# A change to a kernel

A Trainium2 kernel in raw Bass. Each change is traced through the code before it is run; then its result is given, and at the end why.

## The inputs

From the reference program:

~~~python
D_MODEL = 1024
BATCH = 1
SEQ = 256
DEPTH = 1
SSD_INNER = D_MODEL
SSD_HEAD_DIM = 64
SSD_HEADS = SSD_INNER // SSD_HEAD_DIM
SSD_GROUPS = 4
SSD_STATE = 128
SSD_CHUNK = 128
SSD_CONV = 4
SSD_BC = SSD_GROUPS * SSD_STATE
SSD_CONV_CH = SSD_INNER + 2 * SSD_BC
DT_MIN = 0.001
DT_MAX = 0.1
ATT_HEAD_DIM = 64
ATT_HEADS = D_MODEL // 128
ATT_INNER = ATT_HEADS * ATT_HEAD_DIM
Q_BLOCK = 128
N_GROUPS = 4
EXPERTS_PER_GROUP = 4
N_EXPERTS = N_GROUPS * EXPERTS_PER_GROUP
TOP_K = 2
EXPERT_FF = D_MODEL // 2
IN_SIZES = (SSD_INNER, SSD_CONV_CH, SSD_HEADS, ATT_INNER, ATT_INNER, ATT_INNER, ATT_HEADS, D_MODEL, D_MODEL)
N_IN = sum(IN_SIZES)
N_MOD = 6
DEEPNORM_ALPHA = (2 * DEPTH) ** 0.25
DEEPNORM_BETA = (8 * DEPTH) ** -0.25
LN_EPS = 1e-5
DEPTH_2 = 2
HEAD_DIM = 64
ROPE_THETA = 10000.0
NORM_EPS = 1e-6
QUERY_BLOCK = 128
N_MEM = 256
SWA_HEADS = 8
SWA_KV_HEADS = 2
SWA_WINDOW = 128
NSA_HEADS = 8
NSA_KV_GROUPS = 2
NSA_CMP_BLOCK = 32
NSA_CMP_STRIDE = 16
NSA_SEL_BLOCK = 64
def setup_inputs(seed=0):
    out = dict(first_inputs(seed))
    for name, value in second_inputs(seed + 1).items():
        if name != "x":
            out[name + "_2"] = value
    return out
def setup_inputs(seed=0):
    import zlib
    import numpy as np
    out = dict(_drawn_inputs(seed))
    spreads = {}
    factors = {'b_mod': 3.553,
     'conv_b': 5.441,
     'd_skip': 3.688,
     'ssd_norm_w': 4.55,
     'b_router_group': 6.046,
     'b_router_expert': 8.0,
     'swa_sinks_2': 3.651,
     'nsa_pe_k_2': 8.0,
     'mla_q_norm_2': 3.851,
     'norm_xattn_2': 3.464}
    for name, (base, spread) in spreads.items():
        noise = np.random.default_rng([zlib.crc32(name.encode()), seed]).standard_normal(out[name].shape)
        drawn = base * np.exp(spread * noise) if base else spread * noise
        out[name] = jnp.asarray(drawn.astype(out[name].dtype))
    for name, factor in factors.items():
        out[name] = (out[name] * factor).astype(out[name].dtype)
    return out
~~~

## The kernel

This version passes the check below. Parts that the changes do not touch are left out, as marked.

~~~python
from contextlib import ExitStack
import numpy as np
import concourse.bass as bass
from concourse import mybir
F32 = mybir.dt.float32
I32 = mybir.dt.int32
ALU = mybir.AluOpType
ACT = mybir.ActivationFunctionType
AX_X = mybir.AxisListType.X
P = 128
SEQ = 256
TB = SEQ // P
D = 1024
KD = D // P
HALF = 512
# ... lines 16 to 23 left out
OFF_Z, OFF_XBC, OFF_DT, OFF_Q, OFF_K, OFF_V, OFF_F, OFF_GS, OFF_GA = (
    int(v) for v in np.cumsum([0, D, CONV_TILES * P, SSD_HEADS, 512, 512, 512, FOX_HEADS, D]))
N_GROUPS, PER_GROUP = 4, 4
# ... lines 27 to 32 stand in the diff
CMP_BLOCK, CMP_STRIDE = 32, 16
N_CMP = (SEQ - CMP_BLOCK) // CMP_STRIDE + 1
CMP = N_CMP + 1
MLA_Q, MLA_KV, MLA_QK, MLA_ROPE = 384, 256, 96, 32
XH, XD = 4, 128
D_FF = 2816
KFF = D_FF // P
# ... lines 40 to 42 left out
IN_AT = [C_AQ, C_AK, C_BQ, C_KC, C_KW, (C_KW + C_G) // 2, C_G]
SLOTS = 3
SLOT = KD * HALF
# ... lines 46 to 54 stand in the diff
        uses = self.uses[self.part]
        assert name not in uses, name
        uses.append(name)
        return self.start[self.part] + rnd * self.per[self.part] + len(uses) - 1
    def end(self, rounds):
        n = len(self.uses[self.part])
        assert rounds == 1 or n == self.per[self.part], (self.part, n, self.per[self.part])
        self.total += rounds * n
    def nth(self, part, name, rnd=0):
        return self.start[part] + rnd * self.per[part] + self.uses[part].index(name) + 1
class Steps:
    def __init__(self, eng, sem):
        self.eng, self.sem, self.base, self.n, self.rnd, self.per = eng, sem, 0, 0, 0, 0
    def begin(self, rnd, per):
        self.n, self.rnd, self.per = 0, rnd, per
    def done(self, ins):
        ins.then_inc(self.sem, 1)
        self.n += 1
    def settle(self):
        self.eng.wait_ge(self.sem, self.base + self.rnd * self.per + self.n)
    def end(self, rounds=1):
        assert rounds == 1 or self.n == self.per, (self.n, self.per)
        self.base += rounds * self.n
        self.n, self.rnd, self.per = 0, 0, 0
class Named:
    def __init__(self, sem, **parts):
        self.sem, self.parts, self.start, total = sem, {}, {}, 0
        for part, (rounds, names) in parts.items():
            self.parts[part], self.start[part] = names, total
            total += rounds * len(names)
        self.total = total
    def at(self, part, name, rnd=0):
        names = self.parts[part]
        return self.start[part] + rnd * len(names) + names.index(name) + 1
# ... lines 89 to 95 stand in the diff
                + [f"gu{i}" for i in range(KFF // 2)] + [f"fd{i}" for i in range(6)])
FOX_STEPS = [("fox", pp, qb) for pp in range(2) for qb in range(TB)]
# ... lines 98 to 109 left out
ROUND = float(1.5 * 2 ** 23)
TURN = (6.28125, float(np.float32(2 * np.pi - 6.28125) // 2 ** -21 * 2 ** -21))
TURN = (*TURN, float(np.float32(2 * np.pi - TURN[0] - TURN[1])))
# ... lines 113 to 120 stand in the diff
        per = [0] * SLOTS
        for j, name in enumerate(names):
            per[(at + j) % SLOTS] += 16 * PIECES.get(name, 1) * (name != "unused")
        seen = [0] * SLOTS
        for j, name in enumerate(names):
            s = (at + j) % SLOTS
            seen[s] += 16 * PIECES.get(name, 1) * (name != "unused")
            place[part, name] = (s, landed[s] + seen[s], per[s])
        landed = [a + rounds * b for a, b in zip(landed, per)]
# ... lines 130 to 136 stand in the diff
    with ExitStack() as ctx, nc.allow_non_contiguous_dma(reason="small vectors turned onto partitions"):
        def sb(name, shape, dt=F32):
            return ctx.enter_context(nc.sbuf_tensor(name, shape, dt))
        def sem(name):
            return ctx.enter_context(nc.semaphore(name))
        ring = sb("ring", [P, SLOTS, SLOT])
        x_rows = sb("x_rows", [P, TB, D])
        h_rows = sb("h_rows", [P, TB, D])
        h_t = sb("h_t", [P, KD, SEQ])
        ident = sb("ident", [P, P])
        tri = sb("tri", [P, SEQ])
# ... lines 148 to 168 left out
        route_b = sb("route_b", [P, N_GROUPS + N_EXPERTS])
        rt = sb("rt", [P, TB, N_GROUPS + N_EXPERTS])
        rt_s = sb("rt_s", [P, 24, TB, PER_GROUP])
# ... lines 172 to 177 stand in the diff
        var_in = sb("var_in", [P, TB])
        rstd = sb("rstd", [P, TB])
# ... lines 180 to 193 left out
        def view(at, *shape):
            n = int(np.prod(shape))
            assert at + n <= ARENA, (at, shape)
            v = arena[:, at:at + n]
            if len(shape) == 2:
                v = v.rearrange("p (a b) -> p a b", b=shape[1])
            elif len(shape) == 3:
                v = v.rearrange("p (a b c) -> p a b c", b=shape[1], c=shape[2])
            return v
        at = 0
        mod = view(at, 6, D)
        xs = view(at, TB, SSD_HEADS, SSD_P)
        at += 6 * D
# ... lines 207 to 215 stand in the diff
        conv_tanh = view(at, CONV_TILES, SEQ)
        decay = view(at, TB * SSD_GROUPS, SSD_R, P)
# ... lines 218 to 221 left out
        resid = view(at, TB, D)
# ... lines 223 to 239 left out
        at = 0
# ... lines 241 to 278 left out
        at = S_AT + 3072
# ... lines 280 to 283 left out
        def bank(name, first, n):
            ap = ctx.enter_context(nc.psum_tensor(f"ps_{name}", [P, n * HALF], F32))
            return Bank(ap, sem(f"{name}_full"), sem(f"{name}_free"))
        G0, G1 = bank("g0", 0, 1), bank("g1", 1, 1)
# ... lines 288 to 293 stand in the diff
        consts = sem("consts")
        stored = sem("stored")
# ... lines 296 to 299 left out
        sums_exp, forget_ready = sem("sums_exp"), sem("forget_ready")
        seg_exp, seg_cut, decay_ready = sem("seg_exp"), sem("seg_cut"), sem("decay_ready")
# ... lines 302 to 307 stand in the diff
        squares = Named(sem("squares"), first=(1, ["gy"]), layer=(LAYERS, norms), last=(1, ["out"]))
        var_ready = Named(sem("var_ready"), first=(1, ["h", "gy", "ln1", "h2"]), mid=(1, ["ln2"]), layer=(LAYERS, norms), last=(1, ["out"]))
        rstd_ready = Named(sem("rstd_ready"), first=(1, ["h", "gy", "ln1", "h2"]), mid=(1, ["ln2"]), layer=(LAYERS, norms), last=(1, ["out"]))
# ... lines 311 to 313 left out
        masked = Named(sem("scores_masked"), first=(1, [step_tag(s) for s in FOX_STEPS]), layer=(LAYERS, [step_tag(s) for s in LAYER_STEPS]))
        probs = Named(sem("probs_ready"), first=(1, [step_tag(s) for s in FOX_STEPS]), layer=(LAYERS, [step_tag(s) for s in LAYER_STEPS]))
# ... lines 316 to 319 left out
        dve_steps, act_steps, pool_steps = sem("vector_steps"), sem("scalar_steps"), sem("gpsimd_steps")
        used = {}
        def chunk(eng, part, name, rnd=0):
            slot, count, per = PLACE[part, name]
            eng.wait_ge(landed[slot], count + rnd * per)
            return ring[:, slot, :]
        def keys(w, k, n):
            return w[:, 0:k * n].rearrange("p (k n) -> p k n", n=n)
        block = ctx.enter_context(nc.Block())
        @block.tensor
        def _(pe):
            def claim(b, name, rnd=0):
                v = b.turn(name, rnd)
# ... lines 333 to 339 stand in the diff
                for n, b in BANKS.items():
                    b.end(rounds)
            def turned(part, tag, n, rnd=0):
# ... lines 343 to 377 left out
            def score_step(part, step, q, kk, rnd=0):
                kind, pp, qb = step
# ... lines 380 to 382 left out
                for i in range(4):
                    half, pr = divmod(i, 2)
# ... lines 385 to 440 left out
            pe.wait_ge(rows.sem, rows.at("first", "h"))
# ... lines 442 to 467 left out
            for r in range(4):
                tb, half = divmod(r, 2)
# ... lines 470 to 496 left out
            for c in range(TB):
# ... lines 498 to 504 left out
                ins.then_inc(PT.full, 1)
# ... lines 506 to 510 left out
            pe.wait_ge(rows.sem, rows.at("first", "gy"))
# ... lines 512 to 515 left out
            pe.wait_ge(rows.sem, rows.at("first", "mg"))
            turn_rows("mg", [lambda tb, k=k: gate_att[:, tb, k * P:(k + 1) * P] for k in range(KD)])
            turned("first", "mg", 4)
            for name in ["o0", "o1"]:
                product_rows("first", name, name, h_t, keys(chunk(pe, "first", name), KD, HALF), KD, 0, HALF)
            pe.wait_ge(rows.sem, rows.at("first", "h2"))
            turn_rows("h2", [lambda tb, k=k: h_rows[:, tb, k * P:(k + 1) * P] for k in range(KD)])
# ... lines 523 to 559 stand in the diff
                pe.wait_ge(in_layer, 16 * 11 + l * (16 * 11))
                pe.transpose(X.ap[:, 0:G_END], stage[0:G_END, :], ident[0:G_END, 0:G_END]).then_inc(X.full, 1)
                pe.wait_ge(rows.sem, rows.at("layer", "mix", l))
# ... lines 563 to 570 left out
                pe.wait_ge(rows.sem, rows.at("layer", "lat", l))
# ... lines 572 to 582 left out
                pe.wait_ge(rows.sem, rows.at("layer", "twice", l))
                turn_rows("nsc", [pair(kc_twice, 0, i) for i in range(4)], l)
                pe.wait_ge(rows.sem, rows.at("layer", "swa", l))
# ... lines 586 to 589 left out
                pe.wait_ge(rows.sem, rows.at("layer", "nsa", l))
# ... lines 591 to 595 left out
                pe.wait_ge(rows.sem, rows.at("layer", "blk", l))
# ... lines 597 to 602 left out
                pe.wait_ge(rows.sem, rows.at("layer", "hcv", l))
# ... lines 604 to 621 left out
                    pe.wait_ge(probs.sem, probs.at("layer", tag, l))
# ... lines 623 to 633 left out
                pe.wait_ge(rows.sem, rows.at("layer", "mk", l))
# ... lines 635 to 640 left out
                        pe.wait_ge(rows.sem, rows.at("layer", "ob", l))
# ... lines 642 to 646 left out
                pe.wait_ge(rows.sem, rows.at("layer", "merged", l))
# ... lines 648 to 651 left out
                pe.wait_ge(rows.sem, rows.at("layer", "mem", l))
# ... lines 653 to 656 left out
                pe.wait_ge(rows.sem, rows.at("layer", "xattn", l))
# ... lines 658 to 667 left out
                pe.wait_ge(rows.sem, rows.at("layer", "ffn", l))
# ... lines 669 to 674 left out
                for c in range(6):
                    w = keys(chunk(pe, "layer", f"fd{c}", l), KF, D)
                    for k in range(4 * c, min(4 * c + 4, KFF)):
                        if k % 2 == 0:
                            pe.wait_ge(G1.free, G1.nth("layer", f"gu{k // 2}", l))
# ... lines 680 to 691 left out
        def _(sync):
            last = [None] * SLOTS
# ... lines 694 to 702 stand in the diff
                    if name == "dtf":
                        return [cols(t["w_in"][0], OFF_DT, SSD_HEADS), cols(t["w_in"][0], OFF_F, FOX_HEADS)]
# ... lines 705 to 728 left out
            def load(part, name, rnd=0):
                slot, before = PLACE[part, name][0], last[PLACE[part, name][0]]
                if before:
                    where, use = used[before[0], before[1]]
                    if isinstance(where, Bank):
                        sync.wait_ge(where.full, where.nth(before[0], use, before[2]))
                    else:
                        sync.wait_ge(where, use(before[2]))
                pieces = sources(part, name, rnd)
                if name == "cmp":
                    dst = ring[:, slot, 0:2 * 16 * HD].rearrange("p (v j n) -> p v j n", v=2, j=16)
                    dsts = [dst[:, 0], dst[:, 1]]
                elif part == "layer" and name in PAIRED:
                    dst = ring[:, slot, :].rearrange("p (k r f d) -> p k f r d", k=KD, f=2, d=HD)
                    src = pieces[0].rearrange("p k (f r d) -> p k f r d", f=2, d=HD)
                    dsts, pieces = ([v[:, k, f] for k in range(KD) for f in range(2)] for v in (dst, src))
                else:
                    n = sum(s.shape[2] for s in pieces)
                    dst = ring[:, slot, 0:pieces[0].shape[1] * n].rearrange("p (k n) -> p k n", n=n)
                    at_n = np.cumsum([0] + [s.shape[2] for s in pieces])
                    dsts = [dst[:, :, int(at_n[j]):int(at_n[j + 1])] for j in range(len(pieces))]
                for d, s in zip(dsts, pieces):
                    sync.dma_start(d, s).then_inc(landed[slot], 16)
# ... lines 752 to 765 stand in the diff
            sync.wait_ge(out_ready, 1)
            sync.dma_start(out[0].rearrange("(b p) n -> p b n", p=P), h_rows[:, :, :]).then_inc(stored, 16)
            sync.wait_ge(stored, 16)
        @block.gpsimd
        def _(pool):
# ... lines 771 to 799 left out
            pool.sem_inc(consts, 1)
# ... lines 801 to 817 left out
        def _(act):
# ... lines 819 to 872 left out
            for i in range(4):
                take("first", f"xbc{i}", lambda j, i=i: xbc_pad[:, 4 * i + 2 * j:4 * i + 2 * j + 2, CONV_K - 1:])
                if i == 0:
                    act.wait_ge(sp_abs, 1)
                    act.activation(a_log_b[:, :], a_log_b[:, :], ACT.Exp)
                    act.activation(sp[:, 1], sp[:, 1], ACT.Exp, scale=-1.0).then_inc(sp_exp, 1)
# ... lines 879 to 886 left out
            for i in range(2):
                for tb, b in enumerate(G):
                    act.wait_ge(b.full, b.nth("first", f"z{i}"))
                    act.activation(z_silu[:, tb, i * HALF:(i + 1) * HALF], b.ap[:, :], ACT.Tanh, scale=0.5).then_inc(z_tanhed, 1)
# ... lines 891 to 896 left out
            act.wait_ge(X.free, X.nth("first", "sums"))
# ... lines 898 to 900 left out
            act.activation(b_rows[:, :, :], O.ap[:, :].rearrange("p (g n) -> p g n", n=SSD_N), ACT.Copy).then_inc(O.free, 1)
# ... lines 902 to 905 left out
            act.activation(states[:, :, :], S.ap[:, :].rearrange("p (g n) -> p g n", n=SSD_R * SSD_P), ACT.Copy).then_inc(S.free, 1)
# ... lines 907 to 911 left out
            copy_turned("first", "h2", 4, lambda r: h_t[:, 2 * r:2 * r + 2, :])
            act.wait_ge(route_in, 1)
# ... lines 914 to 923 stand in the diff
                    act.dma_start(stage[lo:lo + n, :], t[name][l].rearrange("(t p) -> t p", p=P)).then_inc(in_layer, 16)
                for lo, name in ((G_PEK, "nsa_pe_k_2"), (G_PEV, "nsa_pe_v_2")):
# ... lines 926 to 929 left out
                act.wait_ge(x_ready.sem, x_ready.start["layer"] + l)
# ... lines 931 to 936 left out
                act.wait_ge(var_ready.sem, var_ready.at("layer", "qn", l))
                square_rows("layer", "kvn", lambda tb: proj[:, tb, C_KV:C_KR], lambda tb: lat[:, tb, MLA_Q:], l)
                act.activation(branch_g[:, :, :], proj[:, :, C_BG:C_QA], ACT.Tanh, scale=0.5).then_inc(bg_tanhed, 1)
# ... lines 940 to 956 left out
                act.wait_ge(X.full, X.nth("layer", "cmph", l))
                act.activation(cmp_h[:, 0:2].rearrange("p v g n -> p (v g n)"), X.ap[0:HD, 0:4 * CMP], ACT.Tanh, scale=0.5).then_inc(cmp_tanhed, 1)
                for qb in range(TB):
                    tag = f"cmp0{qb}"
                    n = masked.parts["layer"].index(tag)
                    act.wait_ge(masked.sem, masked.at("layer", tag, l))
                    act.activation(scores[:, n % 2, 0, 0:P], scores[:, n % 2, 0, 0:P], ACT.Exp, scale=-1.0).then_inc(cmp_exp, 1)
# ... lines 964 to 995 left out
        def _(dve):
            st = Steps(dve, dve_steps)
            def over(v, n):
                return v.unsqueeze(2).broadcast_to([v.shape[0], v.shape[1], n])
            def across(v, n):
                return v.unsqueeze(1).broadcast_to([v.shape[0], n, v.shape[1]])
# ... lines 1002 to 1032 left out
            def mask_step(part, step, rnd=0):
                kind, pp, qb = step
                tag, nk = step_tag(step), keys_of(step)
                n = masked.parts[part].index(tag)
                scale = {"mla": MLA_QK, "x": XD}.get(kind, HD) ** -0.5
                s4 = S.ap[:, :].rearrange("p (i n) -> p i n", n=SEQ)[:, :, 0:nk]
                dst = scores[:, n % 2, :, 0:nk]
# ... lines 1040 to 1058 left out
            def finish_step(part, step, dst, rnd=0, gate=None, width=HD):
                tag = step_tag(step)
                n = masked.parts[part].index(tag)
                total, inv = den[:, n % 2, 0:4], rden[:, n % 2, 0:4]
# ... lines 1063 to 1222 left out
            for r in range(4):
                tb, half = divmod(r, 2)
# ... lines 1225 to 1259 left out
            rms_rows("first", "gy", D, LN_EPS, lambda tb: ssd_y[:, tb, :], lambda tb: ssd_y[:, tb, :]).then_inc(rows.sem, 1)
            gain_turned("first", "gy", KD, y_turned, conv_col[:, nc_:])
            for i in range(2):
                for tb, b in enumerate(G):
                    cols = slice(i * HALF, (i + 1) * HALF)
# ... lines 1265 to 1275 left out
            for i in range(2):
                for tb, b in enumerate(G):
                    cols = slice(i * HALF, (i + 1) * HALF)
                    dve.wait_ge(b.full, b.nth("first", f"o{i}"))
                    dve.scalar_tensor_tensor(resid[:, tb, cols], b.ap[:, :], 0.5, mod[:, 2, cols], ALU.mult, ALU.mult).then_inc(b.free, 1)
# ... lines 1281 to 1287 left out
            scale_shift(h_rows[:, :, :], mod[:, 4, :], mod[:, 3, :]).then_inc(rows.sem, 1)
            for tb, b in enumerate(G):
                dve.wait_ge(b.full, b.nth("first", "route"))
                dve.tensor_tensor(rt[:, tb, :], b.ap[:, 0:N_GROUPS + N_EXPERTS], route_b[:, :], ALU.add).then_inc(b.free, 1)
            for b in G:
                dve.wait_ge(b.free, b.nth("first", "route"))
            def small(i):
                return rt_s[:, i]
            def one(i):
                return rt_s[:, i, :, 0]
            def do(ins):
                st.done(ins)
                st.settle()
# ... lines 1301 to 1307 left out
            dve.tensor_tensor(small(0), rt[:, :, 0:N_GROUPS], over(one(2), N_GROUPS), ALU.subtract).then_inc(route_in, 1)
# ... lines 1309 to 1312 left out
            for tb in range(TB):
                st.done(dve.tensor_reduce(rt_s[:, 9, tb, :], rt_m[:, tb, :].rearrange("p (g e) -> p e g", g=N_GROUPS), AX_X, ALU.add))
            st.settle()
            first_best(small(9), 10, 13)
# ... lines 1317 to 1322 stand in the diff
            do(dve.tensor_tensor(one(16), one(16), one(3), ALU.mult))
            do(dve.reciprocal(one(16), one(16)))
            do(dve.tensor_scalar(one(16), one(16), 0.5, None, ALU.mult))
            do(dve.tensor_tensor(one(17), one(16), rt_s[:, 12, :, 1], ALU.mult))
            do(dve.tensor_tensor(small(18), small(13), over(one(16), PER_GROUP), ALU.mult))
            do(dve.tensor_tensor(small(19), small(15), over(one(17), PER_GROUP), ALU.mult))
            do(dve.tensor_tensor(small(18), small(18), small(19), ALU.add))
# ... lines 1330 to 1353 stand in the diff
            with dve.Fori(0, LAYERS) as l:
                st.begin(l, LAYER_DVE_STEPS)
# ... lines 1356 to 1362 left out
                dve.wait_ge(X.full, X.nth("layer", "g_col", l))
                dve.tensor_copy(g_col[:, :], X.ap[:, 0:G_END]).then_inc(X.free, 1)
                rms_rows("layer", "mix", D, RMS_EPS, lambda tb: x_rows[:, tb, :], lambda tb: h_rows[:, tb, :], l).then_inc(rows.sem, 1)
                dve.wait_ge(X.free, X.nth("layer", "g_col", l))
# ... lines 1367 to 1392 left out
                dve.wait_ge(rows.sem, rows.at("layer", "swa", l))
# ... lines 1394 to 1401 left out
                rms_rows("layer", "kvn", MLA_KV, RMS_EPS, lambda tb: proj[:, tb, C_KV:C_KR], lambda tb: lat[:, tb, MLA_Q:], l).then_inc(rows.sem, 1)
# ... lines 1403 to 1407 left out
                dve.wait_ge(rows.sem, rows.at("layer", "nsa", l))
# ... lines 1409 to 1426 left out
                for v in range(2):
                    for half in range(2):
                        lanes = slice(HD * half, HD * half + HD)
# ... lines 1430 to 1474 left out
                for qb in range(TB):
                    dve.wait_ge(O.full, O.nth("layer", f"cmp0{qb}", l))
                    g0 = branch_g[:, qb, :].rearrange("p (h b) -> p h b", b=3)[:, :, 0]
                    dve.tensor_tensor(o_b[:, qb, :].rearrange("p (h d) -> p h d", d=HD), O.ap[:, :].rearrange("p (h d) -> p h d", d=HD),
                                      over(g0, HD), ALU.mult).then_inc(O.free, 1)
# ... lines 1480 to 1483 left out
                attention("layer", WIN_STEPS, crossed(o_b), l, branch(2), end=rows.sem)
                attention("layer", MLA_STEPS, lambda s: o_c[:, s[2], s[1] * SEQ:(s[1] + 1) * SEQ].rearrange("p (i d) -> p i d", d=HD), l)
                for j, name in enumerate("abc"):
                    for half in range(2):
                        for tb, b in enumerate(G):
                            m = merged[:, tb, half * HALF:(half + 1) * HALF]
                            g = gate_t[:, tb, j * D + half * HALF:j * D + (half + 1) * HALF]
                            dve.wait_ge(b.full, b.nth("layer", f"br{name}{half}", l))
                            dve.scalar_tensor_tensor(m if j == 0 else g, g, 1.0, b.ap[:, :], ALU.add, ALU.mult).then_inc(b.free, 1)
                            if j:
                                dve.wait_ge(b.free, b.nth("layer", f"br{name}{half}", l))
# ... lines 1495 to 1500 left out
                rms_rows("layer", "mem", D, RMS_EPS, lambda tb: mem_rows[:, tb, :], lambda tb: mem_rows[:, tb, :], l).then_inc(rows.sem, 1)
# ... lines 1502 to 1507 left out
                rms_rows("layer", "xattn", D, RMS_EPS, lambda tb: x_rows[:, tb, :], lambda tb: h_rows[:, tb, :], l).then_inc(rows.sem, 1)
                gain_turned("layer", "hx", KD, h_t, g_col[:, G_XATTN:], l)
                attention("layer", X_STEPS, lambda s: o_a[:, s[2], :].rearrange("p (i d) -> p i d", d=XD), l, None, XD)
                for half in range(2):
                    for tb, b in enumerate(G):
                        x = x_rows[:, tb, half * HALF:(half + 1) * HALF]
                        dve.wait_ge(b.full, b.nth("layer", f"xo{half}", l))
                        dve.tensor_tensor(x, b.ap[:, :], x, ALU.add).then_inc(b.free, 1)
# ... lines 1516 to 1522 stand in the diff
                    dve.tensor_tensor(ff_t[:, 2 * c:2 * c + 2, :].rearrange("p k n -> p (k n)"), ff_tmp[:, 2 + c % 2, :], G1.ap[:, :], ALU.mult)\
                        .then_inc(G1.free, 1)
# ... lines 1525 to 1530 left out
                dve.sem_inc(x_ready.sem, 1)
                st.settle()
            st.end(LAYERS)
            rms_rows("last", "out", D, RMS_EPS, lambda tb: x_rows[:, tb, :], lambda tb: h_rows[:, tb, :]).then_inc(last_rows, 1)
            dve.wait_ge(last_rows, 1)
            dve.wait_ge(in_ln, 16 * 5)
            dve.tensor_tensor(h_rows[:, :, :], h_rows[:, :, :], across(x_gain, TB), ALU.mult).then_inc(out_ready, 1)
# ... lines 1538 to 1561 left out
~~~

## The check

Each version is built for the chip and then run in the instruction-level simulator with its race detector on. The run must end, and the outputs must be finite and agree with the reference within bounds. A version can fail by a data race, a semaphore race, a deadlock, NaN or inf, wrong values, a read of memory that it has not written, or a refusal by the build. The simulator fills memory that was never written with NaN and refuses most reads of bytes that still belong to an earlier tile.

## Change 1, to the kernel above

~~~diff
--- before.py
+++ after.py
@@ -27,6 +27,10 @@
 N_EXPERTS = N_GROUPS * PER_GROUP
 FF = D // 2
 KF = FF // P
+SLOT_TOKENS = P // 2
+PAIRS = N_EXPERTS // 2
+ROUNDS = SEQ // SLOT_TOKENS
+PICKS = ROUNDS * N_EXPERTS + 2
 ALPHA = float(2.0 ** 0.25)
 LAYERS = 2
 HEADS, HD = 8, 64
@@ -46,9 +50,9 @@
 G_MIX, G_XATTN, G_MEM, G_FFN, G_QN, G_KVN, G_PEK, G_PEV, G_END = (
     int(v) for v in np.cumsum([0, KD, KD, KD, KD, MLA_Q // P, MLA_KV // P, 16, 16]))
 class Bank:
-    def __init__(self, ap, full, free):
+    def __init__(self, ap, full, free, given=0):
         self.ap, self.full, self.free = ap, full, free
-        self.start, self.per, self.uses, self.total = {}, {}, {}, 0
+        self.start, self.per, self.uses, self.total = {}, {}, {}, given
     def begin(self, part, per_round):
         self.part, self.start[part], self.per[part], self.uses[part] = part, self.total, per_round, []
     def turn(self, name, rnd=0):
@@ -89,7 +93,7 @@
 MOD_CHUNKS = [f"mod{i}" for i in range(6 * D // HALF)]
 FIRST_CHUNKS = (MOD_CHUNKS + ["dtf"] + [f"xbc{i}" for i in range(4)] + ["q", "k", "v", "z0", "z1", "ga0", "ga1",
                 "gs0", "gs1", "att", "so0", "so1", "o0", "o1"])
-EXPERT_CHUNKS = ["gate", "up", "down"]
+PAIR_CHUNKS = ["gate0", "up0", "gate1", "up1", "down0", "down1"]
 GATE_CHUNKS = [f"g{i}" for i in range(6)]
 LAYER_CHUNKS = ([f"in{i}" for i in range(6)] + ["g0", "qb", "kvb", "g1", "g2", "g3", "g4", "cmp", "g5"]
                 + ["bra", "brb", "brc", "out0", "out1", "memk", "memv", "xq", "xo"]
@@ -113,8 +117,8 @@
 PI_IN = 3.1415925
 ARENA = 31100
 PIECES = {"in0": 2 * KD, "in2": 2 * KD, "dtf": 2, "cmp": 2, **{f"gu{i}": 2 for i in range(KFF // 2)}}
-PARTS = {"first": (1, FIRST_CHUNKS), "moe": (N_EXPERTS, EXPERT_CHUNKS), "layer": (LAYERS, LAYER_CHUNKS + ["unused"])}
-assert len(PARTS["layer"][1]) % SLOTS == 0 and len(EXPERT_CHUNKS) % SLOTS == 0
+PARTS = {"first": (1, FIRST_CHUNKS), "layer": (LAYERS, LAYER_CHUNKS + ["unused"])}
+assert len(PARTS["layer"][1]) % SLOTS == 0 and len(PAIR_CHUNKS) == 2 * SLOTS
 def place_chunks():
     place, at, landed = {}, 0, [0] * SLOTS
     for part, (rounds, names) in PARTS.items():
@@ -130,7 +134,6 @@
         at += rounds * len(names)
     return place
 PLACE = place_chunks()
-MOE_USES = {"G0": 2, "G1": 2, "S": 1, "P": 1, "O": 0, "X": 0}
 LAYER_USES = {"G0": 40, "G1": 40, "S": 21, "P": 21, "O": 44, "X": 28}
 LAYER_DVE_STEPS = 132
 def two_blocks(nc, t, out):
@@ -172,6 +175,8 @@
         rt_m = sb("rt_m", [P, TB, N_EXPERTS])
         back = sb("back", [P, PER_GROUP])
         gates = sb("gates", [P, TB, N_EXPERTS])
+        rounds_f = sb("rounds_f", [P, 4])
+        rounds_i = sb("rounds_i", [1, 2], I32)
         bn = sb("bn", [P, TB, 2, 6])
         mean_var = sb("mean_var", [P, TB, 2])
         square_sum = sb("square_sum", [P, TB])
@@ -207,9 +212,18 @@
         b_mod = view(at, 1, 6 * D)
         conv = view(at, CONV_TILES, SEQ)
         ssd_y = view(at + CONV_TILES * SEQ, TB, D)
-        moe_acc = view(at, TB, D)
-        expert_t = view(at + 2 * D, 4, HALF)
-        hid_t = view(at + 4 * D, KF, SEQ)
+        pick = view(at, TB, P)
+        pick_g = view(at + SEQ, TB, P)
+        pick_t = view(at + 2 * SEQ, 1, SEQ)
+        taken_t = view(at + D, KD, P)
+        pair_y = view(at + 2 * D, 1, D)
+        expert_t = view(at + 3 * D, 4, KF * SLOT_TOKENS)
+        hid_t = view(at + 4 * D, 2, KF, SLOT_TOKENS)
+        place = view(at + 4 * D + 512, TB, PICKS)
+        gate_of = view(at + 4 * D + 768, TB, PICKS)
+        slot_row = view(at + 5 * D, 1, SLOT_TOKENS)
+        picked = view(at + 5 * D + 64, TB, N_EXPERTS)
+        load_of = view(at + 5 * D + 128, 1, N_EXPERTS)
         at += 6 * D
         PAD = SEQ + CONV_K - 1
         xbc_pad = view(at, CONV_TILES, PAD)
@@ -288,6 +302,9 @@
         S, PT = bank("s", 2, 2), bank("p", 4, 2)
         O, X = bank("o", 6, 1), bank("x", 7, 1)
         G, BANKS = (G0, G1), {"G0": G0, "G1": G1, "S": S, "P": PT, "O": O, "X": X}
+        M0, M1, MO, MX = (Bank(b.ap, sem(f"expert_{n}_full"), sem(f"expert_{n}_free"), given=1)
+                          for n, b in (("g0", G0), ("g1", G1), ("o", O), ("x", X)))
+        EXPERT_BANKS = (M0, M1, MO, MX)
         landed = [sem(f"landed{s}") for s in range(SLOTS)]
         in_x, in_small, in_ln, in_stage, in_route = (sem(n) for n in ("in_x", "in_small", "in_ln", "in_stage", "in_route"))
         in_c, in_vec = sem("in_c"), sem("in_vec")
@@ -302,6 +319,11 @@
         conv_ready, xdt_ready = sem("conv_ready"), sem("xdt_ready")
         route_in, route_out = sem("route_in"), sem("route_out")
         gate_tanhed, ff_used = sem("gate_tanhed"), sem("ff_used")
+        picked_ready, rounds_ready, sums_cleared = sem("picked_ready"), sem("rounds_ready"), sem("sums_cleared")
+        expert_landed = [sem(f"expert_landed{s}") for s in range(SLOTS)]
+        expert_used = sem("expert_used")
+        pick_ready, pick_g_ready = sem("pick_ready"), sem("pick_g_ready")
+        expert_tanhed, expert_steps = sem("expert_tanhed"), sem("expert_steps")
         z_tanhed = sem("z_tanhed")
         norms = ["mix", "qn", "kvn", "mem", "xattn", "ffn"]
         x_ready = Named(sem("x_ready"), mid=(1, ["x"]), layer=(LAYERS, ["ffn"]))
@@ -333,7 +355,7 @@
                 if not (isinstance(v, int) and v == 0):
                     pe.wait_ge(b.free, v)
             def begin(part):
-                per = MOE_USES if part == "moe" else LAYER_USES if part == "layer" else {}
+                per = LAYER_USES if part == "layer" else {}
                 for n, b in BANKS.items():
                     b.begin(part, per.get(n, 0))
             def end(rounds=1):
@@ -523,37 +545,95 @@
             turned("first", "h2", 4)
             pe.wait_ge(in_route, 32)
             product_rows("first", "route", "route", h_t, route_w, KD, 0, N_GROUPS + N_EXPERTS)
+            pe.wait_ge(picked_ready, 1)
+            claim(X, "places")
+            upto, ones = tri[:, 0:P], tri[:, P:SEQ]
+            pe.matmul(X.ap[:, 0:16], upto, picked[:, 0, :], start=True, stop=True)
+            pe.matmul(X.ap[:, 16:32], ones, picked[:, 0, :], start=True, stop=False)
+            pe.matmul(X.ap[:, 16:32], upto, picked[:, 1, :], start=False, stop=True)
+            pe.matmul(X.ap[:, 32:48], ones, picked[:, 0, :], start=True, stop=False)
+            pe.matmul(X.ap[:, 32:48], ones, picked[:, 1, :], start=False, stop=True)
+            pe.matmul(X.ap[:, 48:48 + SLOT_TOKENS], ones, tri[:, 0:SLOT_TOKENS], start=True, stop=True).then_inc(X.full, 1)
             end()
-            begin("moe")
-            with pe.Fori(0, N_EXPERTS) as e:
-                wg = keys(chunk(pe, "moe", "gate", e), KD, HALF)
-                wu = None
-                for f in range(2):
-                    for b, kind in ((G0, "gate"), (G1, "up")):
-                        claim(b, f"{kind}{f}", e)
-                        if kind == "up" and wu is None:
-                            wu = keys(chunk(pe, "moe", "up", e), KD, HALF)
-                        w = wg if kind == "gate" else wu
-                        for i in range(2):
+            def gather(q, name="taken"):
+                pe.wait_ge(pick_ready, q + 1)
+                for j, b in enumerate((MO, MX)):
+                    claim(b, name, q - 1)
+                    for i in range(4):
+                        k = 4 * j + i
+                        for tb in range(TB):
+                            ins = pe.matmul(b.ap[:, i * P:(i + 1) * P], h_rows[:, tb, k * P:(k + 1) * P], pick[:, tb, :],
+                                            start=tb == 0, stop=tb == TB - 1)
+                    ins.then_inc(b.full, 1)
+            def scatter(start=False, stop=False):
+                for tb, b in enumerate((S, PT)):
+                    for half in range(2):
+                        ins = pe.matmul(b.ap[:, half * HALF:(half + 1) * HALF], pick_t[:, 0, tb * P:(tb + 1) * P],
+                                        pair_y[:, 0, half * HALF:(half + 1) * HALF], start=start, stop=stop)
+                    if stop:
+                        ins.then_inc(b.full, 1)
+            begin("mid")
+            pe.wait_ge(sums_cleared, 1)
+            claim(S, "sums")
+            claim(PT, "sums")
+            scatter(start=True)
+            for b in EXPERT_BANKS:
+                b.begin("start", 0)
+            pe.wait_ge(rounds_ready, 1)
+            n_pairs = pe.value_load(rounds_i[0:1, 1:2], min_val=PAIRS, max_val=PAIRS * ROUNDS)
+            gather(0, "taken")
+            for b in EXPERT_BANKS:
+                b.end(1)
+            for b, n in ((M0, 2), (M1, 1), (MO, 2), (MX, 2)):
+                b.begin("moe", n)
+            for b in (MO, MX):
+                pe.wait_ge(b.free, b.nth("start", "taken"))
+            with pe.Fori(0, n_pairs) as q:
+                def weights(j):
+                    pe.wait_ge(expert_landed[j % SLOTS], q * 32 + 16 * (j // SLOTS + 1))
+                    return ring[:, j % SLOTS, :]
+                for b in (MO, MX):
+                    pe.wait_ge(b.free, q * 2 + 1)
+                for e, b in enumerate((M0, M1)):
+                    claim(b, f"hidden{e}", q)
+                    for kind in range(2):
+                        w = keys(weights(2 * e + kind), KD, HALF)
+                        for f in range(KF):
+                            at_f = (kind * KF + f) * SLOT_TOKENS
                             for k in range(KD):
-                                ins = pe.matmul(b.ap[:, i * SEQ:(i + 1) * SEQ], w[:, k, (2 * f + i) * P:(2 * f + i + 1) * P], h_t[:, k, :],
-                                                start=k == 0, stop=k == KD - 1)
-                        ins.then_inc(b.full, 1)
-                used["moe", "gate"], used["moe", "up"] = (G0, "gate1"), (G1, "up1")
-                wd = keys(chunk(pe, "moe", "down", e), KF, D)
-                claim(S, "down", e)
-                claim(PT, "down", e)
-                for k in range(KF):
-                    if k % 2 == 0:
-                        pe.wait_ge(G1.free, G1.nth("moe", f"up{k // 2}", e))
-                    for tb, b in enumerate((S, PT)):
-                        for half in range(2):
-                            ins = pe.matmul(b.ap[:, half * HALF:(half + 1) * HALF], hid_t[:, k, tb * P:(tb + 1) * P],
-                                            wd[:, k, half * HALF:(half + 1) * HALF], start=k == 0, stop=k == KF - 1)
-                        if k == KF - 1:
-                            ins.then_inc(b.full, 1)
-                used["moe", "down"] = (PT, "down")
-            end(N_EXPERTS)
+                                ins = pe.matmul(b.ap[:, at_f:at_f + SLOT_TOKENS], w[:, k, f * P:(f + 1) * P],
+                                                taken_t[:, k, e * SLOT_TOKENS:(e + 1) * SLOT_TOKENS], start=k == 0, stop=k == KD - 1)
+                        ins.then_inc(expert_used if kind == 0 else b.full, 1)
+                    if e == 0:
+                        for y in (MO, MX):
+                            pe.wait_ge(y.free, q * 2 + 2)
+                        pe.wait_ge(M0.free, q * 2 + 1)
+                        scatter()
+                claim(M0, "turned", q)
+                pe.wait_ge(pick_g_ready, q + 1)
+                for tb in range(TB):
+                    ins = pe.transpose(M0.ap[:, tb * P:(tb + 1) * P], pick_g[:, tb, :], ident[:, :])
+                ins.then_inc(M0.full, 1)
+                gather(q + 1)
+                for e, b in enumerate((M0, M1)):
+                    wd = keys(weights(4 + e), KF, D)
+                    pe.wait_ge(b.free, b.nth("moe", f"hidden{e}", q))
+                    lanes = slice(e * SLOT_TOKENS, (e + 1) * SLOT_TOKENS)
+                    for half, y in enumerate((MO, MX)):
+                        if e == 0:
+                            claim(y, "out", q)
+                        for k in range(KF):
+                            ins = pe.matmul(y.ap[lanes, :], hid_t[:, e, k, :], wd[:, k, half * HALF:(half + 1) * HALF],
+                                            start=k == 0, stop=k == KF - 1)
+                        if e == 1:
+                            ins.then_inc(y.full, 1)
+                    if e == 0:
+                        ins.then_inc(expert_used, 1)
+            for y in (MO, MX):
+                pe.wait_ge(y.free, n_pairs * 2 + 2)
+            pe.wait_ge(M0.free, n_pairs * 2 + 1)
+            scatter(stop=True)
+            end()
             begin("layer")
             with pe.Fori(0, LAYERS) as l:
                 claim(X, "g_col", l)
@@ -694,9 +774,6 @@
             def sources(part, name, rnd):
                 def cols(w, lo, n):
                     return w.rearrange("(k p) n -> p k n", p=P)[:, :, lo:lo + n]
-                if part == "moe":
-                    return [{"gate": lambda: cols(t["w_gate"][0, rnd], 0, FF), "up": lambda: cols(t["w_up"][0, rnd], 0, FF),
-                             "down": lambda: cols(t["w_down"][0, rnd], 0, D)}[name]()]
                 if part == "first":
                     if name.startswith("mod"):
                         return [t["w_mod"][0].rearrange("(p k) n -> p k n", p=P)[:, :, int(name[3:]) * HALF:(int(name[3:]) + 1) * HALF]]
@@ -752,14 +829,30 @@
                 last[slot] = (part, name, rnd)
             for name in FIRST_CHUNKS:
                 load("first", name)
-            for name in EXPERT_CHUNKS:
-                load("moe", name, 0)
-            with sync.Fori(1, N_EXPERTS) as e:
-                for name in EXPERT_CHUNKS:
-                    last[PLACE["moe", name][0]] = ("moe", name, e - 1)
-                    load("moe", name, e)
-            for name in EXPERT_CHUNKS:
-                last[PLACE["moe", name][0]] = ("moe", name, N_EXPERTS - 1)
+            for name, use, rnd in last:
+                where, what = used[name, use]
+                sync.wait_ge(where.full, where.nth(name, what, rnd))
+            done_with = {"gate0": (expert_used, lambda q: q * 3 + 2), "up0": (M0.full, lambda q: M0.nth("moe", "hidden0", q)),
+                         "gate1": (expert_used, lambda q: q * 3 + 3), "up1": (M1.full, lambda q: M1.nth("moe", "hidden1", q)),
+                         "down0": (expert_used, lambda q: q * 3 + 4), "down1": (MX.full, lambda q: MX.nth("moe", "out", q))}
+            def load_pair(p, q):
+                for j, name in enumerate(PAIR_CHUNKS):
+                    where, count = done_with[PAIR_CHUNKS[(j + SLOTS) % (2 * SLOTS)]]
+                    sync.wait_ge(where, count(q if j >= SLOTS else q - 1))
+                    w = t[f"w_{name[:-1]}"][0, p * 2 + int(name[-1])].rearrange("(k p) n -> p k n", p=P)
+                    dst = ring[:, j % SLOTS, :].rearrange("p (k n) -> p k n", n=w.shape[2])
+                    sync.dma_start(dst, w).then_inc(expert_landed[j % SLOTS], 16)
+            with sync.Fori(0, PAIRS) as p:
+                load_pair(p, p)
+            sync.wait_ge(rounds_ready, 1)
+            n_rounds = sync.value_load(rounds_i[0:1, 0:1], min_val=1, max_val=ROUNDS)
+            with sync.Fori(1, n_rounds) as again:
+                with sync.Fori(0, PAIRS) as p:
+                    load_pair(p, again * PAIRS + p)
+            for s in range(SLOTS):
+                where, count = done_with[PAIR_CHUNKS[SLOTS + s]]
+                used["moe", f"slot{s}"] = (where, lambda rnd, count=count: count(n_rounds * PAIRS - 1))
+                last[s] = ("moe", f"slot{s}", 0)
             for rnd in range(LAYERS):
                 for name in LAYER_CHUNKS:
                     load("layer", name, rnd)
@@ -914,10 +1007,23 @@
             act.activation(rt_s[:, 1], rt_s[:, 0], ACT.Exp).then_inc(route_out, 1)
             act.wait_ge(route_in, 2)
             act.activation(rt_s[:, 12, :, 1:2], rt_s[:, 12, :, 0:1], ACT.Exp).then_inc(route_out, 1)
-            with act.Fori(0, N_EXPERTS) as e:
-                for f in range(2):
-                    act.wait_ge(G0.full, G0.nth("moe", f"gate{f}", e))
-                    act.activation(expert_t[:, f, :], G0.ap[:, :], ACT.Tanh, scale=0.5).then_inc(gate_tanhed, 1)
+            def take_tokens(at_q):
+                for j, b in enumerate((MO, MX)):
+                    act.wait_ge(b.full, at_q)
+                    act.activation(taken_t[:, 4 * j:4 * j + 4, :], b.ap[:, :].rearrange("p (k n) -> p k n", n=P), ACT.Copy).then_inc(b.free, 1)
+            act.wait_ge(rounds_ready, 1)
+            n_pairs = act.value_load(rounds_i[0:1, 1:2], min_val=PAIRS, max_val=PAIRS * ROUNDS)
+            take_tokens(MO.nth("start", "taken"))
+            with act.Fori(0, n_pairs) as q:
+                for e, b in enumerate((M0, M1)):
+                    act.wait_ge(b.full, b.nth("moe", f"hidden{e}", q))
+                    act.activation(expert_t[:, e, :], b.ap[:, 0:KF * SLOT_TOKENS], ACT.Tanh, scale=0.5).then_inc(expert_tanhed, 1)
+                act.wait_ge(M0.full, M0.nth("moe", "turned", q))
+                act.activation(pick_t[:, 0, :], M0.ap[:, 0:SEQ], ACT.Copy).then_inc(M0.free, 1)
+                take_tokens(MO.nth("moe", "taken", q))
+                for half, b in enumerate((MO, MX)):
+                    act.wait_ge(b.full, b.nth("moe", "out", q))
+                    act.activation(pair_y[:, 0, half * HALF:(half + 1) * HALF], b.ap[:, :], ACT.Copy).then_inc(b.free, 1)
             with act.Fori(0, LAYERS) as l:
                 for lo, name, n in ((G_MIX, "norm_mix_2", KD), (G_XATTN, "norm_xattn_2", KD), (G_MEM, "norm_mem_2", KD), (G_FFN, "norm_ffn_2", KD),
                                     (G_QN, "mla_q_norm_2", 3), (G_KVN, "mla_kv_norm_2", 2)):
@@ -1317,6 +1423,12 @@
             do(dve.scalar_tensor_tensor(small(14), small(13), -MASKED, small(9), ALU.mult, ALU.add))
             first_best(small(14), 11, 15)
             dve.tensor_tensor(one(12), one(11), one(10), ALU.subtract).then_inc(route_in, 1)
+            do(dve.tensor_tensor(small(20), small(13), small(15), ALU.add))
+            for tb in range(TB):
+                st.done(dve.tensor_tensor(picked[:, tb, :].rearrange("p (g e) -> p g e", g=N_GROUPS), over(rt_s[:, 8, tb, :], PER_GROUP),
+                                          across(rt_s[:, 20, tb, :], N_GROUPS), ALU.mult))
+            st.settle()
+            dve.sem_inc(picked_ready, 1)
             dve.wait_ge(route_out, 2)
             do(dve.tensor_reduce(one(3), small(1), AX_X, ALU.add))
             do(dve.tensor_scalar(one(16), rt_s[:, 12, :, 1], 1.0, None, ALU.add))
@@ -1330,24 +1442,66 @@
             for tb in range(TB):
                 st.done(dve.tensor_tensor(gates[:, tb, :].rearrange("p (g e) -> p g e", g=N_GROUPS), over(rt_s[:, 8, tb, :], PER_GROUP),
                                           across(rt_s[:, 18, tb, :], N_GROUPS), ALU.mult))
-            st.done(dve.memset(moe_acc[:, :, :], 0.0))
-            st.settle()
-            with dve.Fori(0, N_EXPERTS) as e:
-                for f in range(2):
-                    dve.wait_ge(gate_tanhed, 2 * e + f + 1)
-                    dve.scalar_tensor_tensor(expert_t[:, 2 + f, :], expert_t[:, f, :], 1.0, G0.ap[:, :], ALU.add, ALU.mult).then_inc(G0.free, 1)
-                    dve.wait_ge(G1.full, G1.nth("moe", f"up{f}", e))
-                    dve.wait_ge(G0.free, G0.nth("moe", f"gate{f}", e))
-                    dve.tensor_tensor(hid_t[:, 2 * f:2 * f + 2, :].rearrange("p k n -> p (k n)"), expert_t[:, 2 + f, :], G1.ap[:, :], ALU.mult)\
-                        .then_inc(G1.free, 1)
-                for tb, b in enumerate((S, PT)):
-                    dve.wait_ge(b.full, b.nth("moe", "down", e))
-                    dve.scalar_tensor_tensor(moe_acc[:, tb, :], b.ap[:, :], gates[:, tb, bass.ds(e, 1)], moe_acc[:, tb, :], ALU.mult, ALU.add)\
+            st.done(dve.memset(pick_t[:, 0, :], 0.0))
+            st.done(dve.memset(pair_y[:, 0, :], 0.0))
+            st.done(dve.memset(place[:, :, PICKS - 2:], 0.0))
+            st.done(dve.memset(gate_of[:, :, PICKS - 2:], 0.0))
+            for i in range(ROUNDS):
+                st.done(dve.tensor_copy(gate_of[:, :, i * N_EXPERTS:(i + 1) * N_EXPERTS], gates[:, :, :]))
+            st.settle()
+            dve.sem_inc(sums_cleared, 1)
+            dve.wait_ge(X.full, X.nth("first", "places"))
+            st.done(dve.tensor_copy(load_of[:, 0, :], X.ap[:, 32:48]))
+            st.done(dve.tensor_copy(slot_row[:, 0, :], X.ap[:, 48:48 + SLOT_TOKENS]))
+            do(dve.tensor_tensor(place[:, :, 0:N_EXPERTS], X.ap[:, 0:32].rearrange("p (t e) -> p t e", t=TB), picked[:, :, :], ALU.mult))
+            dve.sem_inc(X.free, 1)
+            for i in range(1, ROUNDS):
+                st.done(dve.tensor_scalar(place[:, :, i * N_EXPERTS:(i + 1) * N_EXPERTS], place[:, :, 0:N_EXPERTS],
+                                          -float(i * SLOT_TOKENS), None, ALU.add))
+            do(dve.tensor_reduce(rounds_f[:, 0:1], load_of[:, 0, :], AX_X, ALU.max))
+            do(dve.tensor_scalar(rounds_f[:, 1:2], rounds_f[:, 0:1], float(SLOT_TOKENS) + 0.5, 1.0, ALU.is_ge, ALU.add))
+            for i in range(2, ROUNDS):
+                do(dve.scalar_tensor_tensor(rounds_f[:, 1:2], rounds_f[:, 0:1], float(i * SLOT_TOKENS) + 0.5, rounds_f[:, 1:2], ALU.is_ge, ALU.add))
+            do(dve.tensor_scalar(rounds_f[:, 2:3], rounds_f[:, 1:2], float(PAIRS), None, ALU.mult))
+            do(dve.tensor_copy(rounds_i[:, :], rounds_f[0:1, 1:3]))
+            for b in EXPERT_BANKS:
+                dve.sem_inc(b.full, 1)
+                dve.sem_inc(b.free, 1)
+            dve.sem_inc(expert_used, 1)
+            dve.sem_inc(rounds_ready, 1)
+            def pick_slots(q, dst, gate):
+                for j in range(2):
+                    for tb in range(TB):
+                        c = bass.ds(q * 2 + j, 1)
+                        d = dst[:, tb, j * SLOT_TOKENS:(j + 1) * SLOT_TOKENS]
+                        if gate:
+                            ins = dve.tensor_scalar(d, slot_row[:, 0, :], place[:, tb, c], gate_of[:, tb, c], ALU.is_equal, ALU.mult)
+                        else:
+                            ins = dve.tensor_scalar(d, slot_row[:, 0, :], place[:, tb, c], None, ALU.is_equal)
+                return ins
+            n_pairs = dve.value_load(rounds_i[0:1, 1:2], min_val=PAIRS, max_val=PAIRS * ROUNDS)
+            pick_slots(0, pick, False).then_inc(pick_ready, 1)
+            pick_slots(0, pick_g, True).then_inc(pick_g_ready, 1)
+            dve.wait_ge(MX.full, MX.nth("start", "taken"))
+            es = Steps(dve, expert_steps)
+            with dve.Fori(0, n_pairs) as q:
+                es.begin(q, 2)
+                dve.wait_ge(MX.full, q * 2 + 1)
+                pick_slots(q + 1, pick, False).then_inc(pick_ready, 1)
+                for e, b in enumerate((M0, M1)):
+                    n = KF * SLOT_TOKENS
+                    dve.wait_ge(expert_tanhed, q * 2 + e + 1)
+                    es.done(dve.scalar_tensor_tensor(expert_t[:, 2 + e, :], expert_t[:, e, :], 1.0, b.ap[:, 0:n], ALU.add, ALU.mult))
+                    es.settle()
+                    dve.tensor_tensor(hid_t[:, e, :, :].rearrange("p k n -> p (k n)"), expert_t[:, 2 + e, :], b.ap[:, n:2 * n], ALU.mult)\
                         .then_inc(b.free, 1)
+                dve.wait_ge(M0.full, M0.nth("moe", "turned", q))
+                pick_slots(q + 1, pick_g, True).then_inc(pick_g_ready, 1)
+            for tb, b in enumerate((S, PT)):
+                dve.wait_ge(b.full, b.nth("mid", "sums"))
+                dve.tensor_tensor(resid[:, tb, :], b.ap[:, :], mod[:, 5, :], ALU.mult).then_inc(b.free, 1)
             for b in (S, PT):
-                dve.wait_ge(b.free, b.nth("moe", "down", N_EXPERTS - 1))
-            st.done(dve.tensor_tensor(resid[:, :, :], moe_acc[:, :, :], across(mod[:, 5, :], TB), ALU.mult))
-            st.settle()
+                dve.wait_ge(b.free, b.nth("mid", "sums"))
             residual_norm("mid", "ln2", ln_rows[:, 2, :], ln_rows[:, 3, :]).then_inc(x_ready.sem, 1)
             dve.wait_ge(x_ready.sem, 1)
             st.end()
@@ -1516,7 +1670,7 @@
                 rms_rows("layer", "ffn", D, RMS_EPS, lambda tb: x_rows[:, tb, :], lambda tb: h_rows[:, tb, :], l).then_inc(rows.sem, 1)
                 gain_turned("layer", "hf", KD, h_t, g_col[:, G_FFN:], l)
                 for c in range(KFF // 2):
-                    dve.wait_ge(gate_tanhed, 2 * N_EXPERTS + (KFF // 2) * l + c + 1)
+                    dve.wait_ge(gate_tanhed, l * (KFF // 2) + c + 1)
                     dve.scalar_tensor_tensor(ff_tmp[:, 2 + c % 2, :], ff_tmp[:, c % 2, :], 1.0, G0.ap[:, :], ALU.add, ALU.mult).then_inc(G0.free, 1)
                     dve.wait_ge(G1.full, G1.nth("layer", f"gu{c}", l))
                     dve.wait_ge(G0.free, G0.nth("layer", f"gu{c}", l))
~~~

### Trace

1. Hunks, in order.
 - Constants: 64 slots per expert, 8 pairs, up to 4 rounds, PICKS = 66.
 - `Bank` gets `given`, a starting count.
 - Chunks become six per pair, and "moe" leaves PARTS and MOE_USES.
 - `rounds_f` and `rounds_i` are new. Arena views `pick`, `pick_g`, `pick_t`, `taken_t`, `pair_y`, `expert_t`, `hid_t`, `place`, `gate_of`, `slot_row`, `picked`, `load_of` replace `moe_acc` and the old ones.
 - M0, M1, MO, MX alias the g0, g1, o, x banks. New semaphores appear.
 - PE: place counts in X, then gather, hidden, scatter, turn and down.
 - Sync: `load_pair` with dynamic rounds. ACT: copies and Tanh. DVE: picks, places and rounds, with the sums read from S and PT. The layer wait on `gate_tanhed` is rebased.

2. Arena offsets within the 6D region, in floats: `pick` 0-256, `pick_g` 256-512, `pick_t` 512-768, `taken_t` 1024-2048, `pair_y` 2048-3072, `expert_t` 3072-4096 (4*256), `hid_t` 4096-4608, `place` 4608-4740, `gate_of` 4864-4996, `slot_row` 5120-5184, `picked` 5184-5216, `load_of` 5248-5264. None overlap. The old holders `conv` (CONV_TILES*256) and `ssd_y` are finished before h2. The added SBUF is tens of bytes.

3. Are the place counts right? `upto` gives an inclusive count if `tri[k,m]` is one for m >= k; its fill is left out. Block 1 adds all of block 0 through `ones`. `slot_row` is column sums of tri, so 1..64. In X each accumulating group opens with start=True and finishes before the next start, so cleared bits never spoil an open sum. Unpicked tokens get 0, then -64i, and never equal 1..64.

4. Does the round count hold? A load of 64 gives 1, 65 gives 2, 193 gives 4 by the tests at 64.5, 128.5 and 192.5. `rounds_i` receives rounds and 8*rounds. `do` settles before `rounds_ready`, and sync, PE and ACT wait on it before `value_load`. DVE has itself settled.

5. Bounds of `place`: the pick for q+1 reads column 2(q+1)+j. The largest trip is q=31, giving 65 < 66. Columns 64 and 65 are set by memset, 0-15 by the product, 16-63 by three shifts. `gate_of` is filled in four copies plus its tail. Every byte read is written.

6. Counts of the expert banks. DVE adds 1 to each full and free before `rounds_ready`. In "start", MO and MX claim free >= 1, and "taken" is 2. M0 and M1 end with total 1, MO and MX with 2. `claim(b, name, q - 1)` with q=0 multiplies -1 by per 0, so it stays 1.
 In "moe": M0 hidden0 full = 2q+2, turned = 2q+3. M1 hidden1 = q+2. MO and MX taken = 2q+3, out = 2q+4.

7. Is `taken_t` ready at hidden q? PE waits free >= 2q+1. At q=0 this is weak, but the pre-loop wait on `b.nth("start","taken")` = 2 covers it. At q=5 it asks 11 = 2+2*4+1, the taken copy of trip 4. ACT's overwrite in trip q waits for MO.full 2q+3 and MX.full 2q+3, posted after both hidden products, and MATMULs complete in program order.

8. Scatter in trip q wants `pair_y` and `pick_t` of q-1: free >= 2q+2 covers out(q-1), and M0.free >= 2q+1 covers turned(q-1). At q=0 both operands are zeros from memset, ordered by `sums_cleared`. ACT rewrites them only after turned(q) and out(q), which PE issues after the scatter. The final scatter waits 2n+2 and 2n+1, matching. S and PT see start=True once and only start=False afterwards, and no other matmul clears those banks.

9. `pick`: DVE rewrites it after MX.full >= 2q+1, which is gather(q) of trip q-1. For q=0 the pre-loop wait for 2 serves. Gather(q+1) waits pick_ready >= q+2, posted at the top of DVE trip q. `pick_g`: transposed after pick_g_ready >= q+1, rewritten after turned(q). The increment sits on the last of four DVE writes; the VectorE queue is strict FIFO.

10. `expert_t` and `hid_t`: ACT writes `expert_t[:, e]` after hidden(q), which PE claims only after DVE's free of q-1. The DVE product settles with 2q+1 or 2q+2 on `expert_steps`, closing the same-engine read-after-write the Trainium skill's VectorE page warns of. DVE writes `hid_t` after hidden(q), later in PE order than down(q-1). PE waits M.free before the down product. M0 halves: gate 0-255, up 256-511, one bank.

11. Down writes `y.ap[lanes]` at partitions 0 and 64. The PSUM page says start clears only the quadrants written, so expert 1's start leaves expert 0's sums alone. The e = 0 pass claims "out" for both lanes, free >= 2q+3, after the taken copy. DVE never reads MO or MX, and ACT reads a bank only after its full, so no collision.

12. Ring loads. Slots: gate0/up1 on 0, up0/down0 on 1, gate1/down1 on 2. At q=0: M1.full >= 1, expert_used >= 1, MX.full >= 2 (gather 0, which needs no weights), then expert_used >= 2, M0.full >= 2, expert_used >= 3. At q=7: 8, 22, 16, 23, 16, 24; each is the previous holder's last use. PE waits landed q*32+16 or +32. One load per slot is in flight, so no shared increment. Before these, sync waits for so1, o0 and o1. Afterwards `used["moe", ...]` gives layer loads the count for n_rounds*8-1.

13. Could the cycle lock? Trip q: DVE pick(q+1), PE hidden0, scatter, hidden1, turned, gather, down; ACT hidden0, hidden1, turned, taken, out; DVE hidden0, hidden1, then waits for turned. Every wait refers to an earlier item, so it moves. With one round, `sync.Fori(1, n_rounds)` must run zero trips; the loop's lowering is not printed. If it ran once, sync would wait for uses that never come.

14. Alias order: G0 and G1 were freed by DVE before `rounds_ready`; X places was settled before it. After the loop PE has waited frees of M0, MO and MX, and M1 within down, so layer claims on the ordinary banks are safe. `resid` reads one PSUM operand each from S and PT after "sums", and frees are waited.

15. Picked before use: small(13) was read straight after its own `first_best` call, so small(15) from the same helper is settled too. Layer `gate_tanhed` restarts at zero: l*11+c+1, consistent with the removed 32 expert increments. The factor 0.5 stays in the gates. Token rows, slots and weight layouts agree across gather, down and scatter.

16. Weighing: no count or lifetime fails. Riskiest is `pair_y`/`pick_t` reuse, closed by `pe.wait_ge(y.free, q * 2 + 2)` and M0.free. Residual doubt is the zero-trip dynamic loop and the unseen `tri` fill. The forecast is a pass.

Verdict before the run: it passes the check (chance of passing: 80 in 100).

### Result

The version failed with a data race.

~~~text
RaceCondition: Single-core race (core 0)
READ(gates) without proper synchronization with prior op WRITE(gates) which is DVE instruction #270, but this READ is only synchronized with DVE instructions through #269.
Prior Instruction I-5334 : DVE TensorTensor wait:S[vector_steps]>=169 out=[dt.float32@gates_set:[[32, 128], [1, 16]]] in=[dt.float32@rt_s_set+64:[[192, 128], [1, 4], [0, 4]], dt.float32@rt_s_set+144:[[192, 128], [0, 4], [1, 4]]] op=AluOpType.mult  update:S[vector_steps]++1
Current Instruction I-5340 : DVE TensorCopy out=[dt.float32@arena_set+11008:[[31100, 128], [66, 2], [1, 16]]] in=[dt.float32@gates_set:[[32, 128], [1, 32]]]  update:S[vector_steps]++1
~~~

## Trying a fix

The message names two Vector engine instructions. Prior I-5334, DVE instruction #270, waits `vector_steps` >= 169 and writes `gates` for tb 0. Current I-5340 has no wait, reads all 32 floats of `gates` per partition and writes the arena at 11008, which is `gate_of` (6144 + 4864): the first copy of `for i in range(ROUNDS)`. Between them stand the tb 1 write and four memsets, none with a wait, so only work through #269 is settled. Queue order alone does not make the read safe. The change put the `gate_of` copies ahead of the `st.settle()` that follows them. A repair must wait for both gate products after their loop. One settle there covers all four copies. The other printed reads of `place`, `load_of`, `slot_row`, `gate_of` and `rounds_f` already follow a settle.

~~~diff
--- before.py
+++ after.py
@@ -1443,4 +1443,5 @@
                 st.done(dve.tensor_tensor(gates[:, tb, :].rearrange("p (g e) -> p g e", g=N_GROUPS), over(rt_s[:, 8, tb, :], PER_GROUP),
                                           across(rt_s[:, 18, tb, :], N_GROUPS), ALU.mult))
+            st.settle()
             st.done(dve.memset(pick_t[:, 0, :], 0.0))
             st.done(dve.memset(pair_y[:, 0, :], 0.0))
~~~

The new wait counts both `gates` writes, so every `gate_of` copy reads finished data. It adds no increment: later `vector_steps` targets and LAYER_DVE_STEPS stay the same, and the counted steps precede it on the same queue, so it cannot lock. No space is added. What remains is a later fault hidden by this early stop, in the expert loop, the dynamic round loop or the aliased banks; their printed counts agree, so a pass is more likely. Chance of passing: 77 in 100.

The patched version deadlocked.

~~~text
DeadlockException: Deadlock detected!
simulate(): machine quiescent with 8 timeline(s) still parked — deadlock:
  The program has branches, so an instruction said to be still to come may never run.
  Core 0: SP is stuck at I-3614 (DMACopy, kernel.py:844): expert_used (Sem159) is 25 and must be >= 26. Everything found on this core that adds to it has run; DVE I-5376 (EventSemaphore, just before kernel.py:1483) is the last in program order.
  Core 0: PE is stuck at I-6531 (FusedRegOps, just before kernel.py:380): landed1 (Sem121) is 160 and must be >= 416. SP I-3638 (DMACopy, kernel.py:828) would add 16, but comes 10 instructions after I-3614, where SP is stuck; 65 more instructions would add to it.
[cut]
~~~

### A second try, on top of the first

The first fault is gone: the race on `gates` no longer shows, and a deadlock it hid does. SP waits for `expert_used` >= 26 in `load_pair`. The count is 25: one from DVE and three for each of eight pairs, so PE ran `n_pairs` = 8, one round. The 26 is `q * 3 + 2` at q = 8, the wait before loading up1. So SP entered `sync.Fori(1, n_rounds)` although `n_rounds` is 1. The loop evidently runs its body before testing its end. PE then waits in the layer part for `landed1` >= 416, which SP never reaches. The message is cut there. A repair must never give that loop zero trips. Counting from 0 takes in the first round. Its first load already waited for `M1.full` >= 1, posted just before `rounds_ready`, so nothing is given up.

~~~diff
--- before.py
+++ after.py
@@ -843,9 +843,7 @@
                     dst = ring[:, j % SLOTS, :].rearrange("p (k n) -> p k n", n=w.shape[2])
                     sync.dma_start(dst, w).then_inc(expert_landed[j % SLOTS], 16)
-            with sync.Fori(0, PAIRS) as p:
-                load_pair(p, p)
             sync.wait_ge(rounds_ready, 1)
             n_rounds = sync.value_load(rounds_i[0:1, 0:1], min_val=1, max_val=ROUNDS)
-            with sync.Fori(1, n_rounds) as again:
+            with sync.Fori(0, n_rounds) as again:
                 with sync.Fori(0, PAIRS) as p:
                     load_pair(p, again * PAIRS + p)
~~~

The outer loop now runs at least once, and the pairs take q = 0 to 7 for one round, as PE counts them. Waiting for `rounds_ready` first cannot lock, since DVE posts it without any expert load. After it, down0 gives `expert_used` >= 25, which is reached, and `in0` brings `landed1` to 416. The remaining risk is a fault in the layer part, whose counts and aliased banks no run has yet exercised after the change. Chance of passing: 85 in 100.

The patched version passed the check.

The first try ran the settle alone, and the race on `gates` no longer showed. The new loop bound was run only on top of it, and the patched version was not run on a chip. Both cure real faults. "So nothing is given up" is too strong: the gate0 and up0 loads could go out before `rounds_ready`. "No run has yet exercised" is too, as PE had already passed the layer's `g_col` work. The settle could as well follow the `gate_of` memset.

## Why change 1 failed

Two rules decide the case. A Vector read of bytes that an earlier Vector instruction wrote needs a wait covering that write or an explicit drain between them; the Trainium skill's VectorE page says the DRAIN after every DVE op does not make it safe. Before the change, the `st.settle()` after the `moe_acc` memset stood between the `gates` products and their reader in the expert loop.

The second rule is the one the deadlock shows: a dynamic `Fori` whose start equals its end still runs its body once, so its trip count must be at least one or the loop must be skipped. The old `sync.Fori(1, N_EXPERTS)` had fifteen trips, fixed when the kernel is built. The change made the end a loaded value whose stated minimum is 1, equal to the start. The extra trip asked for loads that no engine would use. The waits of its first three loads could be met, but from up1 on they counted on uses that never come.

From the race on `gates` harm on a chip is unlikely, but this was not run. The Trainium skill's VectorE page says DRAIN does not make a same-engine read-after-write safe, yet reports that one intervening DVE op removed the stale reads it measured. Four memsets stand here. The page is thus laxer than the message.

The trace in hindsight. Step 5 fell short. It recorded "`gate_of` is filled in four copies plus its tail. Every byte read is written", which checks that bytes are written but not that the source `gates` is complete when read. No step asked which wait lies between `st.done(dve.tensor_tensor(gates[...]))` and the copies.

Step 10 knew the rule and applied it only to `expert_t`. Step 15 applied it to `small(15)` and then left the routing code. Step 16 concluded that "no count or lifetime fails", which the missing wait on `gates` makes false. The printed code showed that fault: `Steps.done` only increments and `settle` alone waits.

Step 13 named the second fault: "If it ran once, sync would wait for uses that never come." The deadlock bears that out. The loop's lowering is not printed, so the step could only doubt, and step 16 weighed the doubt too lightly against its pass. With `min_val=1` in the `value_load`, a start of 1 left zero trips open, and a start of 0, as in the patched version, did not.

The semaphore counts in steps 6 to 12 recount correctly.

To carry over. When a change adds a reader on the same Vector queue after writes that only increment a step counter, find the wait between each source's last write and that reader. A later settle that once covered the old reader may now come after the new one. When a loop's end becomes a loaded value, check its smallest value against the start: a loop meant to run zero times may run once.
